# A change to a kernel

A Trainium2 kernel in raw Bass. Each change is traced through the code before it is run; then its result is given, and at the end why.

## The inputs

From the reference program:

~~~python
D_MODEL = 1024
BATCH = 1
SEQ = 512
DEPTH = 2
N_MEM = 256
HEAD_DIM = 64
ROPE_DIM = HEAD_DIM // 4
ROPE_THETA = 500000.0
RMS_EPS = 1e-6
N_TOK_HEADS = 12
N_MEM_HEADS = 4
MIX_WIDTH = (N_TOK_HEADS + N_MEM_HEADS) * HEAD_DIM
MEM_Q = N_MEM_HEADS * HEAD_DIM
D_FF = ((8 * D_MODEL // 3 + 255) // 256) * 256
Q_BLOCK = 128
DSA_KV_RANK = 128
DSA_NOPE = HEAD_DIM - ROPE_DIM
IDX_HEADS = 8
IDX_DIM = 64
DSA_TOPK_MAX = 256
DSA_COLS = [N_TOK_HEADS * HEAD_DIM, DSA_KV_RANK, ROPE_DIM,
            IDX_HEADS * IDX_DIM, IDX_DIM, IDX_HEADS, MEM_Q]
NSA_GROUPS = 2
NSA_HPG = N_TOK_HEADS // NSA_GROUPS
CMP_LEN = 32
CMP_STRIDE = 16
CMP_HIDDEN = 128
SLC_LEN = 64
SLC_TOP_MAX = 16
WIN = 512
NSA_Q_BLOCK = 64
FORCE_SCORE = 1e9
NSA_KV = NSA_GROUPS * HEAD_DIM
NSA_COLS = [N_TOK_HEADS * HEAD_DIM, NSA_KV, NSA_KV, NSA_KV, NSA_KV, NSA_KV, NSA_KV,
            N_TOK_HEADS * 3, MEM_Q]
N_A = (DEPTH + 1) // 2
N_B = DEPTH // 2
N_MIXERS = 2
N_GLA_LAYERS = (DEPTH + 1) // 2
def setup_inputs(seed=0):
    out = dict(first_inputs(seed))
    for name, value in second_inputs(seed + 1).items():
        if name != "x":
            out[name + "_2"] = value
    return out
def setup_inputs(seed=0):
    import zlib
    import numpy as np
    out = dict(_drawn_inputs(seed))
    spreads = {}
    factors = {'mem_norm': 8.0,
     'dsa_ckv_norm': 4.453,
     'nsa_cmp_pos_k': 64.0,
     'gla_b_gate_up_2': 8.0,
     'swa_sinks_2': 8.0,
     'ffn_norm': 3.913,
     'nsa_cmp_pos_v': 5.606,
     'nsa_cmp_k_w1': 4.038,
     'nsa_cmp_k_w2': 3.84}
    for name, (base, spread) in spreads.items():
        noise = np.random.default_rng([zlib.crc32(name.encode()), seed]).standard_normal(out[name].shape)
        drawn = base * np.exp(spread * noise) if base else spread * noise
        out[name] = __import__('jax').numpy.asarray(drawn.astype(out[name].dtype))
    for name, factor in factors.items():
        out[name] = (out[name] * factor).astype(out[name].dtype)
    return out
~~~

## The kernel

This version passes the check below. Parts that the changes do not touch are left out, as marked.

~~~python
from collections import namedtuple
from contextlib import ExitStack
import numpy as np
import concourse.bass as bass
from concourse import mybir
F32 = mybir.dt.float32
F32R = mybir.dt.float32r
BF16 = mybir.dt.bfloat16
I32 = mybir.dt.int32
ALU = mybir.AluOpType
ACT = mybir.ActivationFunctionType
AX = mybir.AxisListType
P = 128
SEQ, D, N_MEM, DEPTH = 512, 1024, 256, 2
KT = D // P
# ... lines 16 to 24 left out
GLA_HEADS, GLA_CHUNK = 4, 64
N_CHUNK = SEQ // GLA_CHUNK
GATE_NORM = 16.0
SWA_PAIRS = 8
# ... lines 29 to 31 left out
RING = 4
RAW = 2
AHEAD = RING - 1
# ... lines 35 to 71 left out
        for half in range(2):
# ... lines 73 to 79 left out
JOBS = plan()
# ... lines 81 to 86 left out
JOB, CHUNK, SMALL = {}, {}, {}
_chunks = _small = 0
for _name, _c in JOBS:
    CHUNK[_name], SMALL[_name] = _chunks, _small
# ... lines 91 to 102 left out
AFTER_ADD = ["mlppre0", "mixpre1", "mlppre1"]
# ... lines 104 to 114 left out
FIRST = {
# ... lines 116 to 121 left out
SWA_HEADS = 2 * SWA_PAIRS
# ... lines 123 to 129 left out
def numbered(kind):
    groups, n = [], UNIT0[kind]
    for places in groups_of(kind):
        units, start = [], 0
        for head, qt, branch in places:
            end = start + P * len(key_tiles(kind, qt))
# ... lines 136 to 139 left out
def key_tiles(kind, qt):
    if kind.startswith("mem"):
        return list(range(N_MEM // P))
    if kind == "swa":
        return [qt - 1, qt] if qt else [0]
    return list(range(qt + 1))
SWA_START = [sum(P * len(key_tiles("swa", before)) for before in range(qt)) for qt in range(TT + 1)]
# ... lines 147 to 150 left out
def program(nc, A):
    with ExitStack() as ctx:
# ... lines 153 to 156 left out
        with ExitStack() as s:
# ... lines 158 to 160 left out
            mem_hi = [sb("mem_hi0", [P, KT, N_MEM], F32R, s), mem_hi1]
            mem_lo = [sb("mem_lo0", [P, KT, N_MEM], F32R, s), mem_lo1]
# ... lines 163 to 246 left out
        with ExitStack() as s:
            sq_q = sb("sq_q", [P, KT, SEQ], where=s)
# ... lines 249 to 255 left out
            o_tok2 = sb("o_tok2", [P, TT, D], where=s)
# ... lines 257 to 264 left out
        with ExitStack() as s:
            h_hi = sb("h_hi", [P, KT, SEQ], F32R, s)
            h_lo = sb("h_lo", [P, KT, SEQ], F32R, s)
        with ExitStack() as s:
            prob_groups = sb("prob_groups", [P, 2 * 10 * P], where=s)
            probT_groups = sb("probT_groups", [P, 2 * 10 * P], where=s)
        h_room = sb("h_room", [P, 2 * KT, SEQ])
        tmp = sb("tmp", [P, 2, SEQ])
        sq = sb("sq", [P, 2, SEQ])
# ... lines 274 to 278 left out
        w_lo = sb("w_lo", [P, RING, KT * P], F32R)
# ... lines 280 to 302 left out
        def gains_at(name, k):
            return cols[:, bass.ds(GAINS.index(name) * KT + k, 1)]
        relu_l, weighed, rope_t0 = sq, [sqacc, spare], tmp
# ... lines 306 to 314 stand in the diff
            n = TT * (head % 2) + qt
            return t[:, n:n + 1]
        def of_head(t, head):
# ... lines 318 to 330 left out
        def concat_of(n):
            return (cat_hi, cat_lo) if n < 2 else (h_hi, h_lo)
# ... lines 333 to 354 left out
        hi_ready, lo_ready = sem("hi_ready"), sem("lo_ready")
# ... lines 356 to 383 left out
        q_rounded, q_split, k_rounded, k_split = sem("q_rounded"), sem("q_split"), sem("k_rounded"), sem("k_split")
        scores_ready, max_ready, probs_ready = sem("scores_ready"), sem("max_ready"), sem("probs_ready")
        masking = sem("masking")
        swa_turned, swa_moved, swa_valued, swa_out = sem("swa_turned"), [sem("swa_moved0"), sem("swa_moved1")], sem("swa_valued"), sem("swa_out")
# ... lines 388 to 392 left out
        cat_rounded, cat_split, first_query_moved = sem("cat_rounded"), sem("cat_split"), sem("first_query_moved")
# ... lines 394 to 412 left out
        def wait_product(eng, name, later=0):
            chunks = dict(JOBS)[name]
            if chunks:
                eng.wait_ge(chunks_used, CHUNK[name] + chunks + later)
            else:
                eng.wait_ge(small_done, SMALL[name] + 1)
# ... lines 419 to 489 left out
        def _(pool):
            def rest(t, per=0, i=0):
                pool.wait_ge(hi_ready, t + 1 + per * i)
                nc.gpsimd.tensor_tensor(w_lo[:, t % RING, :], w_raw[:, t % RAW, :],
                                        w_hi[:, t % RING, :].bitcast(F32), ALU.subtract).then_inc(lo_ready, 1)
            def rests(t, end):
                while t < end and t % RING:
                    rest(t)
                    t += 1
                loops = (end - t) // RING
                if loops:
                    with pool.Fori(0, loops) as i:
                        for u in range(RING):
                            rest(t + u, RING, i)
                for t in range(t + loops * RING, end):
                    rest(t)
# ... lines 506 to 512 left out
            def add_gated(k):
                units = group(1, k)
                head, first, second = units[0].head, units[0].qt, units[2].qt
# ... lines 516 to 528 left out
            def shift_sink(head):
                pool.wait_ge(max_ready, UNIT0["swa"] + TT * (head + 1))
# ... lines 531 to 534 left out
            def rests_behind(name):
                b = AFTER_ADD.index(name)
                def added(k):
                    pool.wait_ge(m_scaled, KT * b + k + 1)
                    nc.gpsimd.tensor_tensor(x[:, k, :], x[:, k, :], tmp[:, ADDED_BY_POOL.index(k), :], ALU.add).then_inc(x_added_by_pool, 1)
                def rest_of(k):
                    pool.wait_ge(gain_made, RESTS_BY_POOL * b + k + 1)
                    nc.gpsimd.tensor_tensor(h_lo[:, k, :], gained[:, k, :], h_hi[:, k, :].bitcast(F32), ALU.subtract).then_inc(post_split[1], 1)
# ... lines 543 to 547 left out
            def norms(start, names):
                for name in names:
                    end = CHUNK[FIRST[name]] + AHEAD
# ... lines 551 to 570 left out
            rests(7, 8)
            for k in range(KT):
                pool.wait_ge(mem_gained, k + 1)
                nc.gpsimd.tensor_tensor(mem_lo[1][:, k, :], memx[:, k, :], mem_hi[1][:, k, :].bitcast(F32), ALU.subtract).then_inc(mem_rest, 1)
            rests(8, 9)
# ... lines 576 to 579 left out
            end = CHUNK["wo0.0"] + AHEAD
            rests(start, end - 1)
            pool.wait_ge(q_split, 2)
# ... lines 583 to 585 left out
            rests(end - 1, end)
            start = end
            end = CHUNK["wo1.0"] + AHEAD
            for pairs, chunk in (((0, 1, 2), "gates"), ((3,), "qmem1.0"), ((4,), "wo1.0"), ((5,), "wo1.1")):
                rests(start, CHUNK[chunk] + 1)
# ... lines 591 to 593 left out
            rests(start, end - 1)
            memory_queries_scaled(1, qmem1, rstd_nsa)
            rests(end - 1, end)
            for k in range(len(groups_of("nsa"))):
# ... lines 598 to 606 stand in the diff
            rests(start, N_CHUNKS)
            for n, k in enumerate(range(BY_PE, KT - 1)):
                pool.wait_ge(m_scaled, KT * len(FOLLOWED) + LAST_ORDER.index(k) + 1)
# ... lines 610 to 613 left out
        def _(pe):
# ... lines 615 to 617 left out
            def chunk_ready(t, per=0, i=0):
                pe.wait_ge(lo_ready, t + 1 + per * i)
            def three(out, w, xs, first, last, swap=False):
                (wh, wl), (xh, xl) = w, xs
                for n, (a, b) in enumerate(((wh, xh), (wh, xl), (wl, xh))):
                    if swap:
                        a, b = b, a
                    r = nc.tensor.matmul(out, a, b, start=first and n == 0, stop=last and n == 2)
                return r
# ... lines 627 to 629 left out
            def two_after_post(names, norm):
                b, tiles = AFTER_ADD.index(norm), [(CHUNK[name], of(name)[:, :]) for name in names]
# ... lines 632 to 662 left out
            def add_scaled(post, k):
                pe.wait_ge(m_scaled, KT * SUMMED.index(post) + LAST_ORDER.index(k) + 1)
                nc.tensor.matmul(x_bank(k), ident[:, :], tmp[:, k % 2, :], start=False, stop=True).then_inc(x_summed, 1)
# ... lines 666 to 677 left out
            def column_tile(name, hs=(h_hi, h_lo), n=SEQ, last=True, norm=None, gla=False):
# ... lines 679 to 681 left out
                for k in range(0 if norm else KT):
                    if gla:
                        pe.wait_ge(go_split, k + 1)
                    r = three(of(name)[:, 0:n], slot(t, k), (hs[0][:, k, :], hs[1][:, k, :]), k == 0, last and k == KT - 1)
                if norm:
                    r = after_norm(of(name)[:, 0:n], t, hs, norm)
                if last:
                    r.then_inc(chunks_used, 1)
            def first_column_tiles():
                t = CHUNK["kx"]
                pe.wait_ge(hi_ready, t + 1)
                for k in range(KT):
                    wh, wl = slot(t, k)
                    rounded("attn0", k)
                    nc.tensor.matmul(of("kx")[:, :], wh, h_hi[:, k, :], start=k == 0, stop=False)
                    if k:
                        normed("attn0", k - 1)
                        nc.tensor.matmul(of("kx")[:, :], slot(t, k - 1)[0], h_lo[:, k - 1, :], start=False, stop=False)
                    if k == 0:
                        chunk_ready(t)
                    nc.tensor.matmul(of("kx")[:, :], wl, h_hi[:, k, :], start=False, stop=False)
                normed("attn0", KT - 1)
                nc.tensor.matmul(of("kx")[:, :], slot(t, KT - 1)[0], h_lo[:, KT - 1, :], start=False, stop=True).then_inc(chunks_used, 1)
                t = CHUNK["qidx0"]
                pe.wait_ge(hi_ready, t + 1)
                for k in range(KT):
                    nc.tensor.matmul(of("qidx0")[:, :], slot(t, k)[0], h_hi[:, k, :], start=k == 0, stop=False)
                    nc.tensor.matmul(of("qidx0")[:, :], slot(t, k)[0], h_lo[:, k, :], start=False, stop=False)
                chunk_ready(t)
# ... lines 711 to 727 stand in the diff
                bank_free(JOB[job])
                if name != "widx":
                    wait_evacuated(pe, name)
# ... lines 731 to 748 left out
            def spread(out, by_token, tiles=TT):
                for a in range(tiles):
# ... lines 751 to 760 left out
            def sum_post(name):
                job, follow, s = f"sum.{name}", name in FOLLOWED, SUMS.index(name)
                bank_free(JOB[job])
                first = name.startswith("mlppost")
# ... lines 765 to 825 left out
            def group_transposes(unit):
                pe.wait_ge(probs_ready, unit.n + 3)
                pe.wait_ge(probT_ready[unit.n % 2], unit.n // 2 + 1)
                weights = in_group(prob_groups, unit)
# ... lines 830 to 833 left out
            def group_values(units):
                if units[0].n >= 8:
                    pe.wait_ge(o_done, units[0].n - 2)
                for place, unit in enumerate(units):
                    pe.wait_ge(probT_ready[unit.n % 2], unit.n // 2 + 2)
                    weights, kts = in_group(probT_groups, unit), key_tiles(unit.kind, unit.qt)
# ... lines 840 to 912 left out
            def swa_scores(head, qt):
                if head:
                    pe.wait_ge(probs_ready, UNIT0["swa"] + TT * (head - 1) + qt + 3)
                if qt == 0:
                    pe.wait_ge(q_split, 2 * 12 + head + 1)
                kts = key_tiles("swa", qt)
                out = swa_scores_bank(qt)[:, 0:P * len(kts)]
                for part, k in enumerate(k_swa):
                    r = nc.tensor.matmul(out, q_swa[:, head, qt * P:(qt + 1) * P], k[:, head // 8, kts[0] * P:(qt + 1) * P],
                                         start=part == 0, stop=part == 1)
                r.then_inc(scores_ready, 1)
            def swa_transposes(head, half):
                pe.wait_ge(probs_ready, UNIT0["swa"] + TT * head + 2 * half + 4)
                if head:
                    pe.wait_ge(swa_moved[half], head)
                for c in range(SWA_START[2 * half], SWA_START[2 * half + 2], P):
                    to = c - SWA_START[2 * half]
                    r = nc.tensor.transpose(probT_bank[half][:, to:to + P], prob_swa[:, head % 2, c:c + P], ident[:, :])
                r.then_inc(swa_turned, 1)
            def swa_values(head):
                if head >= 2:
                    pe.wait_ge(swa_out, head - 1)
                sums = o_bank[head % 2][:, 0:TT * (HD + 1)].rearrange("p (a n) -> p a n", a=TT)
# ... lines 936 to 974 stand in the diff
                for j in range(2, 4):
                    turn_output(n, prefix, o_tok, j)
                bank_free(JOB[follow])
                chunk_ready(t)
                for k in range(KT):
                    pe.wait_ge(cat_split, KT * n + k + 1)
                    r = three(of(follow)[:, :], slot(t, k), (hs[0][:, k, :], hs[1][:, k, :]), k == 0, k == KT - 1)
                    if k + 4 < KT:
                        turn_output(n, prefix, o_tok, k + 4)
                r.then_inc(chunks_used, 1)
            def turn_output(n, prefix, o_tok, j):
                out = of(f"{prefix}.{j}")
                if n < 2:
                    outputs_there(n, j)
                if j >= 4:
                    pe.wait_ge(cat_split, KT * n + j - 3)
                for a in range(TT):
                    r = nc.tensor.transpose(out[:, a * P:(a + 1) * P], o_tok[:, a, j * P:(j + 1) * P], ident[:, :])
                r.then_inc(small_done, 1)
            def up(prefix, tiles, norm):
                n0, t0 = JOB[f"{prefix}.0"], CHUNK[f"{prefix}.0"]
                def products(u, i=0):
                    bank_free(n0 + u, 4, i)
                    chunk_ready(t0 + u, 4, i)
                    out = bank[(n0 + u) % 2][:, :]
                    for k in range(KT):
                        r = three(out, slot(t0 + u, k), (h_hi[:, k, :], h_lo[:, k, :]), k == 0, k == KT - 1)
# ... lines 1002 to 1009 left out
            def up_late(prefix, tiles, norm):
# ... lines 1011 to 1019 left out
                after_norm(tile(0), t0, (h_hi, h_lo), norm).then_inc(chunks_used, 1)
# ... lines 1021 to 1060 left out
            def turn(name):
                wait_evacuated(pe, name)
                nc.tensor.matmul(turned_bank(name)[:, :], perm[:, :], rope_tile(name)[0], start=True, stop=True).then_inc(turned, 1)
# ... lines 1064 to 1078 left out
            turn("qidx3")
# ... lines 1080 to 1095 left out
            token_tiles("mv0", 2, range(2), (mem_hi[0], mem_lo[0]))
# ... lines 1097 to 1101 left out
            nc.tensor.matmul(of("dsa_k")[:, :], w_uk[:, :], ckv_n[:, :], start=True, stop=True).then_inc(small_done, 1)
            for a in range(TT):
                r = nc.tensor.matmul(of("dsa_v")[:, a * HD:(a + 1) * HD], ckv_n[:, a * P:(a + 1) * P], w_uv[:, :], start=True, stop=True)
# ... lines 1105 to 1111 stand in the diff
                chunk_ready(t)
                for k in range(KT):
                    if k in middle:
                        query_turn(middle[k])
                    r = three(of(name)[:, :], slot(t, k), (h_hi[:, k, :], h_lo[:, k, :]), k == 0, k == KT - 1)
                r.then_inc(chunks_used, 1)
            def query_turn(j):
                pe.wait_ge(q_crossed, j + 1)
                nc.tensor.matmul(of(f"q0.{j}")[:, :], perm[:, :], tmp[:, j % 2, :], start=False, stop=True, skip_group_check=True).then_inc(q_turned, 1)
# ... lines 1121 to 1127 left out
            pe.wait_ge(q_split, 2)
            filler(6, bank[2])
            wait_evacuated(pe, "mv1")
            pe.wait_ge(k_split, 1)
            pe.wait_ge(q_split, 12)
# ... lines 1133 to 1137 left out
            for l in range(DEPTH):
                if l == 1:
# ... lines 1140 to 1198 left out
                    def first_group_scores(half):
                        if half == 0:
                            pe.wait_ge(cmp_shifted, TOK_HEADS // 2)
                            pe.wait_ge(q_split, 24)
# ... lines 1203 to 1258 left out
            def gla_states(h):
# ... lines 1260 to 1262 left out
                last = N_CHUNK - 1
                if h:
                    pe.wait_ge(state_made, last * h)
                for n in range(last):
                    o = GLA_CHUNK * (n % 2)
                    if n >= 4:
                        pe.wait_ge(state_made, last * h + n - 3)
# ... lines 1270 to 1310 left out
            for l in range(DEPTH):
                if l == 1:
# ... lines 1313 to 1335 left out
                    def third_scores():
                        wait_evacuated(pe, f"sq{KT - 2}")
# ... lines 1338 to 1341 left out
                    wait_evacuated(pe, f"sq{KT - 1}")
# ... lines 1343 to 1366 left out
        def _(act):
            following = [0]
            def split(t, per=0, i=0):
                act.wait_ge(raw_loaded[t % RAW], 16 * (t // RAW + 1) + 16 * per // RAW * i)
                if per or t >= RING:
                    act.wait_ge(chunks_used, t - RING + 1 + per * i)
                nc.scalar.activation(w_hi[:, t % RING, :], w_raw[:, t % RAW, :], ACT.Copy).then_inc(hi_ready, 1)
            def split_ahead(t):
                while following[0] <= min(t + AHEAD, N_CHUNKS - 1):
                    split(following[0])
                    following[0] += 1
            def product(name, c=None):
                n = dict(JOBS)[name]
                if n:
                    split_ahead(CHUNK[name] + n - 1)
                wait_product(act, name)
            def move(name, out, src=None, func=ACT.Copy, **how):
                product(name)
                nc.scalar.activation(out, of(name)[:, 0:SEQ] if src is None else src, func, **how).then_inc(evacuated[JOB[name] % 2], 1)
# ... lines 1386 to 1393 left out
            def round_gained(name):
                b = AFTER_ADD.index(name)
                def rounded(k):
                    wait_added(act, b, k)
                    nc.scalar.activation(h_hi[:, k, :], added_tile(k), ACT.Identity, scale=col(name, k)).then_inc(gain_rounded, 1)
# ... lines 1399 to 1420 left out
            def move_now(name, out, src=None, **how):
                wait_product(act, name)
                nc.scalar.activation(out, of(name)[:, 0:SEQ] if src is None else src, ACT.Copy, **how).then_inc(evacuated[JOB[name] % 2], 1)
# ... lines 1424 to 1451 left out
            def round_queries(kind, j, tile, heads=(0, 1), **how):
                for hh, (part, hi, _) in enumerate(both_heads(kind, j, tile)):
                    if hh not in heads:
                        continue
                    nc.scalar.activation(hi, part, ACT.Copy, **how).then_inc(q_rounded, 1)
# ... lines 1457 to 1459 left out
            def group_exponentials(unit):
# ... lines 1461 to 1463 left out
                weights = in_group(prob_groups, unit)
# ... lines 1465 to 1467 left out
            def group_move(unit):
# ... lines 1469 to 1471 left out
                weights = in_group(probT_groups, unit)
                nc.scalar.activation(weights, probT_bank[unit.n % 2][:, 0:weights.shape[1]], ACT.Copy).then_inc(probT_ready[unit.n % 2], 1)
# ... lines 1474 to 1510 left out
            def swa_exponentials(head, qts):
                for qt in qts:
                    act.wait_ge(max_ready, UNIT0["swa"] + TT * head + qt + 1)
                    if head >= 2:
                        act.wait_ge(swa_turned, 2 * (head - 2) + qt // 2 + 1)
                    weights = prob_swa[:, head % 2, SWA_START[qt]:SWA_START[qt + 1]]
                    nc.scalar.activation(weights, swa_scores_bank(qt)[:, 0:P * len(key_tiles("swa", qt))], ACT.Exp, bias=of_unit(nmax, head, qt),
                                         scale=-1.0).then_inc(probs_ready, 1)
            def swa_move(head, half):
# ... lines 1520 to 1526 stand in the diff
                act.wait_ge(sink_shifted, head + 1)
                if head >= 2:
                    act.wait_ge(swa_out, head - 1)
                nc.scalar.activation(of_head(sinkexp, head), of_head(sink_shift, head), ACT.Exp).then_inc(sink_ready, 1)
            def concat(prefix, n):
                hi, _ = concat_of(n)
                for j in range(KT):
                    name = f"{prefix}.{j}"
                    product(name)
                    nc.scalar.activation(hi[:, j, :], of(name)[:, :], ACT.Copy).then_inc(cat_rounded, 1)
            def loop(t0, steps, per, body):
                split_ahead(t0 - 1)
# ... lines 1539 to 1542 left out
                if over:
                    last = steps - 1
                    body(last, lambda u: split_ahead(t0 + per * last + u))
            def up_gated(l):
                t0 = CHUNK[f"up{l}.0"]
                def body(i, ahead):
                    for f in range(2):
# ... lines 1550 to 1552 left out
                        nc.scalar.activation(sq[:, f, :], sq[:, f, :], ACT.Silu).then_inc(silu_done, 1)
                        ahead(2 * f + 1)
                        act.wait_ge(act_made, c + 1 + 2 * i)
                        nc.scalar.activation(act_hi[:, bass.ds(2 * i + f, 1), :].rearrange("p a n -> p (a n)"), tmp[:, f, :], ACT.Copy).then_inc(act_rounded, 1)
                loop(t0, FT // 2, 4, body)
            def up_relu(l, half):
                t0, n0 = CHUNK[f"mup{l}{half}.0"], JOB[f"mup{l}{half}.0"]
                c0 = 2 * FT + HALF_FT * (2 * l + half)
                def body(i, ahead):
                    for f in range(4):
# ... lines 1563 to 1565 left out
                        nc.scalar.activation(sq[:, f % 2, :], bank[(n0 + f) % 2][:, :], ACT.Relu).then_inc(relu_done, 1)
                        act.wait_ge(act_made, c0 + f + 1 + 4 * i)
                        nc.scalar.activation(mact_hi[:, bass.ds(4 * i + f, 1), :].rearrange("p a n -> p (a n)"), tmp[:, f % 2, :], ACT.Copy).then_inc(act_rounded, 1)
                loop(t0, HALF_FT // 4, 4, body)
            def down(prefix, per_tile, step, name, src):
                t0, n0 = CHUNK[f"{prefix}.0"], JOB[f"{prefix}.0"]
                def body(i, ahead):
                    for j in range(step):
# ... lines 1574 to 1582 left out
                        nc.scalar.activation(sq[:, j % 2, :], tile, ACT.Square).then_inc(sq_done, 1)
# ... lines 1584 to 1597 left out
            def memory_hi(l):
                for k in range(KT):
                    nc.scalar.activation(mem_hi[l][:, k, :], memx[:, k, :], ACT.Identity, scale=col(f"mem{l}", k)).then_inc(mem_rounded, 1)
# ... lines 1601 to 1617 left out
            for k in range(KT):
                act.wait_ge(x_in[k], 16)
                nc.scalar.activation(h_hi[:, k, :], x[:, k, :], ACT.Identity, scale=col("attn0", k)).then_inc(gain_rounded, 1)
# ... lines 1621 to 1704 left out
            for l in range(DEPTH):
                if l == 1:
# ... lines 1707 to 1716 left out
                    def round_rotated(j):
                        act.wait_ge(roped, 8 + j)
                        round_queries("nsa", j, q1r[:, j % 2, :])
# ... lines 1720 to 1731 left out
                    product("cmp_k")
# ... lines 1733 to 1737 left out
                    product("cmp_v")
# ... lines 1739 to 1742 left out
                    r.then_inc(evacuated[JOB["cmp_v"] % 2], 1)
                    for j in range(4, 6):
                        move(f"q1.{j}", q1[:, j, :], scale=SCALE)
# ... lines 1746 to 1752 stand in the diff
                        r.then_inc(evacuated[JOB[name] % 2], 1)
# ... lines 1754 to 1759 stand in the diff
                    round_rotated(5)
                    move("qmem1.0", qmem1[:, 0, :], scale=SCALE)
                    product("gatesT")
# ... lines 1763 to 1767 left out
                concat(f"cat{l}", l)
                for j in range(KT):
                    split_ahead(CHUNK[f"wo{l}.{j}"])
                    wait_evacuated(act, f"wo{l}.{j}")
                    nc.scalar.activation(h_hi[:, j, :], x[:, j, :], ACT.Identity, scale=col(f"ffn{l}", j)).then_inc(gain_rounded, 1)
# ... lines 1773 to 1779 left out
            split_ahead(CHUNK["gk0"])
# ... lines 1781 to 1797 left out
            def gla_values(h, part):
                name, first = f"gv{h}.{part}", 2 * (part == "b")
# ... lines 1800 to 1819 left out
            for stage, h in GLA_STAGES:
# ... lines 1821 to 1824 left out
                elif stage == "keys":
                    name = f"gket{h}"
                    move(name, k_endT[:, h % 2, :, :], of(name)[:, :].rearrange("p (a n) -> p a n", a=TT))
                elif stage == "outputs":
                    if h:
                        act.wait_ge(go_rooted, h)
                    for a in range(TT):
                        act.wait_ge(go_ready, 2 * h + a // 2 + 1)
                        of_tokens = slice(a % 2 * 2 * P, (a % 2 + 1) * 2 * P)
                        nc.scalar.activation(sq[:, a // 2, of_tokens], go_bank[a // 2][:, of_tokens], ACT.Square,
# ... lines 1835 to 1839 left out
                elif stage == "split":
# ... lines 1841 to 1844 left out
            for l in range(DEPTH):
                if l == 1:
                    split_ahead(CHUNK["sk"])
                    root_late("mixpre1")
                    split_ahead(CHUNK["sv"])
                    act.wait_ge(swa_biased, 1)
                    round_keys(sk[:, :], k_swa[0])
# ... lines 1852 to 1861 stand in the diff
                        if head + 2 < SWA_HEADS:
                            swa_exponentials(head + 2, (0, 1))
                        swa_move(head + 1, 1)
# ... lines 1865 to 1874 stand in the diff
                    split_ahead(CHUNK[f"mix{l}.{j}"])
                    wait_evacuated(act, f"mix{l}.{j}")
                    square(j, f"mixpost{l}", m[:, j, :])
                name = f"mix{l}.{KT - 1}"
                product(name)
# ... lines 1880 to 1899 left out
        def _(dve):
# ... lines 1901 to 1974 left out
            def rest_of_queries(kind, j, tile, heads=(0, 1)):
                dve.wait_ge(q_rounded, 2 * (split_queries(kind)[2] + j) + 2)
                for hh, (part, hi, lo) in enumerate(both_heads(kind, j, tile)):
                    if hh not in heads:
                        continue
                    nc.vector.tensor_tensor(lo, part, hi.bitcast(F32), ALU.subtract).then_inc(q_split, 1)
# ... lines 1981 to 1998 left out
            def group_move(unit):
# ... lines 2000 to 2002 left out
                weights = in_group(probT_groups, unit)
                nc.vector.tensor_copy(weights, probT_bank[unit.n % 2][:, 0:weights.shape[1]]).then_inc(probT_ready[unit.n % 2], 1)
# ... lines 2005 to 2082 left out
            def swa_maximum(head, qt):
                dve.wait_ge(scores_ready, UNIT0["swa"] + TT * head + qt + 1)
                if head >= 2 and qt == 0:
                    dve.wait_ge(sink_shifted, head - 1)
                n = P * len(key_tiles("swa", qt))
                masked_minimum(swa_scores_bank(qt)[:, 0:n], masks_b[:, 2 * P - n:2 * P], nsinks[:, head:head + 1], TT * (head % 2) + qt)
            def swa_output(head):
                sums = o_bank[head % 2][:, 0:TT * (HD + 1)].rearrange("p (a n) -> p a n", a=TT)
                dve.wait_ge(swa_valued, head + 1)
                dve.wait_ge(sink_ready, head + 1)
                nc.vector.tensor_tensor(of_head(oscale, head), sums[:, :, HD], of_head(sinkexp, head), ALU.add).then_inc(sum_ready, 1)
                dve.wait_ge(sum_ready, head + 1)
                nc.vector.reciprocal(of_head(rinv, head), of_head(oscale, head)).then_inc(rinv_ready, 1)
# ... lines 2096 to 2104 stand in the diff
            def rest_late(name, k):
                dve.wait_ge(gain_rounded, KT * GAINED.index(name) + k + 1)
                nc.vector.scalar_tensor_tensor(h_lo[:, k, :], x[:, k, :], col(name, k), h_hi[:, k, :].bitcast(F32),
# ... lines 2108 to 2113 left out
            def up_gated(l):
                n0, t0 = JOB[f"up{l}.0"], CHUNK[f"up{l}.0"]
                with dve.Fori(0, FT // 2) as i:
                    for f in range(2):
# ... lines 2118 to 2120 left out
                        nc.vector.tensor_tensor(sq[:, f, :], bank[b % 2][:, :], rstd_late[:, :], ALU.mult).then_inc(gate_normed, 1)
# ... lines 2122 to 2124 left out
                        nc.vector.tensor_tensor(tmp[:, f, :], bank[(b + 1) % 2][:, :], rstd_late[:, :], ALU.mult).then_inc(up_normed, 1)
# ... lines 2126 to 2128 left out
                        nc.vector.tensor_tensor(tmp[:, f, :], sq[:, f, :], tmp[:, f, :], ALU.mult).then_inc(act_made, 1)
# ... lines 2130 to 2133 left out
            def up_relu(l, half):
                n0, t0 = JOB[f"mup{l}{half}.0"], CHUNK[f"mup{l}{half}.0"]
                c0, r0 = 2 * FT + HALF_FT * (2 * l + half), HALF_FT * (2 * l + half)
                with dve.Fori(0, HALF_FT // 4) as i:
                    for f in range(4):
                        b = n0 + f
                        dve.wait_ge(relu_done, r0 + f + 1 + 4 * i)
                        nc.vector.tensor_tensor(tmp[:, f % 2, :], sq[:, f % 2, :], bank[b % 2][:, :], ALU.mult).then_inc(act_made, 1)
# ... lines 2142 to 2147 left out
            def down(prefix, per_tile, step_, name, dst, add):
# ... lines 2149 to 2152 left out
                def tiles(i, last=False):
                    for j in range(step_):
# ... lines 2155 to 2170 left out
                        if name == "final":
                            dve.wait_ge(gained_sq_done, j + 1 + step_ * i)
                            dve.wait_ge(gained_sq_added, j + 2 + step_ * i)
                            nc.vector.tensor_tensor(spare[:, :], spare[:, :], tmp[:, j % 2, :], ALU.add).then_inc(gained_sq_added, 1)
# ... lines 2175 to 2247 left out
            def rest_of_rotated(j):
                dve.wait_ge(q_rounded, 2 * j + 2)
                for part, hi, lo in both_heads("dsa", j, of(f"q0.{j}")):
                    nc.vector.scalar_tensor_tensor(lo, part, SCALE, hi.bitcast(F32), ALU.mult, ALU.subtract).then_inc(q_split, 1)
# ... lines 2252 to 2265 left out
            for l in range(DEPTH):
                if l == 1:
                    inverse_late("attn1", rstd_nsa)
                    def compressed_input(name, c):
                        wait_product(dve, name)
                        nc.vector.tensor_tensor(tmp[:, c, :], of(name)[:, :], rstd_nsa[:, :], ALU.mult).then_inc(evacuated[JOB[name] % 2], 1)
# ... lines 2272 to 2336 left out
            def gla_gate(h):
# ... lines 2338 to 2351 left out
                last = cum[:, :, GLA_CHUNK - 1:GLA_CHUNK].to_broadcast([P, N_CHUNK, GLA_CHUNK])
                nc.vector.tensor_tensor(g_end[:, :].rearrange("p (n c) -> p n c", c=GLA_CHUNK), last, cum, ALU.subtract).then_inc(g_diffed, 1)
# ... lines 2354 to 2420 left out
            for l in range(DEPTH):
                if l == 1:
# ... lines 2423 to 2445 left out
                    last = KT - 1
                    for j in range(last):
                        projected(f"sq{j}", j + 2, sq_q[:, j, :], col("swa_b_q", j), SCALE)
                        if 0 < j < last - 1:
# ... lines 2450 to 2458 stand in the diff
                        if head + 2 < SWA_HEADS:
                            for qt in (0, 1):
                                swa_maximum(head + 2, qt)
                        if head >= 0:
                            swa_output(head)
                        if head + 2 < SWA_HEADS:
                            for qt in (2, 3):
# ... lines 2466 to 2476 stand in the diff
                    wait_product(dve, name)
                    if j == KT - 1:
                        dve.wait_ge(sq_done, KT * SUMS.index(f"mixpost{l}") + KT)
# ... lines 2480 to 2487 left out
                def add_normed_before(name):
# ... lines 2489 to 2492 left out
                    def scaled(k):
                        if k in ADDED_BY_POOL:
                            to = tmp[:, ADDED_BY_POOL.index(k), :]
# ... lines 2496 to 2587 left out
        for half in range(2):
# ... lines 2589 to 2596 left out
    half = ROPE // 2
# ... lines 2598 to 2651 left out
~~~

## The check

Each version is built for the chip and then run in the instruction-level simulator with its race detector on. The run must end, and the outputs must be finite and agree with the reference within bounds. A version can fail by a data race, a semaphore race, a deadlock, NaN or inf, wrong values, a read of memory that it has not written, or a refusal by the build. The simulator fills memory that was never written with NaN and refuses most reads of bytes that still belong to an earlier tile.

## Change 1, to the kernel above

~~~diff
--- before.py
+++ after.py
@@ -306,9 +306,9 @@
         prob, probT = tmp, sq
         bank = [ctx.enter_context(nc.psum_tensor(f"bank{b}", [P, SEQ], F32)) for b in range(8)]
         score_bank, probT_bank, o_bank = bank[2:4] + bank[0:2], bank[4:6], bank[6:8]
-        def swa_part(t, head, first, end):
-            start = 10 * P * (head % 2)
-            return t[:, start + SWA_START[first]:start + SWA_START[end]]
+        def swa_turned_part(head, first, end):
+            t = (tmp, sq)[head % 2]
+            return t[:, :, :].rearrange("p a n -> p (a n)")[:, SWA_START[first]:SWA_START[end]]
         def swa_scores_bank(qt):
             return (score_bank[0], score_bank[1], of(f"sq{KT - 2}"), of(f"sq{KT - 1}"))[qt]
         def of_unit(t, head, qt):
@@ -598,9 +598,7 @@
                 add_gated(k)
             start = norms(end, ["mlppre0", "mixpre1"])
             end = CHUNK["mix1.0"] + AHEAD
-            rests(start, end - 1)
-            pool.wait_ge(q_split, 36)
-            rests(end - 1, end)
+            rests(start, end)
             for head in range(SWA_HEADS):
                 shift_sink(head)
             start = norms(end, ["mlppre1"])
@@ -711,17 +709,29 @@
                 for k in range(KT):
                     r = nc.tensor.matmul(of("qidx0")[:, :], slot(t, k)[1], h_hi[:, k, :], start=False, stop=k == KT - 1)
                 r.then_inc(chunks_used, 1)
-            def token_tiles(name, chunks, tiles, hs=(h_hi, h_lo)):
+            def token_tiles(name, chunks, tiles, hs=(h_hi, h_lo), rests_last=False):
                 t = CHUNK[name]
                 assert t % RING < RING - 1
                 bank_free(JOB[name])
-                chunk_ready(t + 1)
+                if rests_last:
+                    pe.wait_ge(hi_ready, t + 2)
+                else:
+                    chunk_ready(t + 1)
                 for n, a in enumerate(tiles):
                     for k in range(KT):
                         w = [part[:, t % RING:t % RING + 2, k * P:(k + 1) * P] for part in (w_hi, w_lo)]
                         xs = (hs[0][:, k, a * P:(a + 1) * P], hs[1][:, k, a * P:(a + 1) * P])
                         out = of(name)[:, n * 2 * P:(n + 1) * 2 * P].rearrange("p (c n) -> p c n", c=2)
-                        r = three(out, w, xs, k == 0, k == KT - 1, swap=True)
+                        if rests_last:
+                            for x_part in xs:
+                                nc.tensor.matmul(out, x_part, w[0], start=k == 0 and x_part is xs[0], stop=False)
+                        else:
+                            r = three(out, w, xs, k == 0, k == KT - 1, swap=True)
+                    if rests_last:
+                        chunk_ready(t + 1)
+                        for k in range(KT):
+                            r = nc.tensor.matmul(out, hs[0][:, k, a * P:(a + 1) * P], w_lo[:, t % RING:t % RING + 2, k * P:(k + 1) * P],
+                                                 start=False, stop=k == KT - 1)
                 r.then_inc(*((chunks_used, 2) if chunks else (small_done, 1)))
             def to_tokens(name, tile):
                 job = f"{name}T"
@@ -936,39 +946,41 @@
                 for qt in range(TT):
                     if qt % 2 == 0:
                         pe.wait_ge(swa_moved[qt // 2], head + 1)
-                    weights, kts = swa_part(probT_groups, head, qt, qt + 1), key_tiles("swa", qt)
+                    weights, kts = swa_turned_part(head, qt, qt + 1), key_tiles("swa", qt)
                     for n, kt in enumerate(kts):
                         for rows in (slice(0, HD), slice(HD, P)):
                             r = nc.tensor.matmul(sums[rows, qt, :], weights[:, n * P + rows.start:n * P + rows.stop], sv[:, kt, head // 8, :],
                                                  start=n == 0, stop=n == len(kts) - 1)
                 r.then_inc(swa_valued, 1)
+            def swa_turn(j):
+                pe.wait_ge(swa_out, 2 * j + 2)
+                turn_output(2, "scat", o_tok2, j)
             def swa_round(head):
                 swa_transposes(head + 1, 0)
                 if head + 2 < SWA_HEADS:
                     for qt in (0, 1):
                         swa_scores(head + 2, qt)
                 swa_values(head)
+                if head + 2 == SWA_HEADS:
+                    swa_turn(0)
                 swa_transposes(head + 1, 1)
                 if head + 2 < SWA_HEADS:
                     for qt in (2, 3):
                         swa_scores(head + 2, qt)
             def swa_concat():
                 t = CHUNK["mix1.0"]
-                def turn(j):
-                    pe.wait_ge(swa_out, 2 * j + 2)
-                    turn_output(2, "scat", o_tok2, j)
-                turn(0)
-                turn(1)
+                swa_turn(1)
+                pe.wait_ge(swa_moved[0], SWA_HEADS)
+                swa_turn(2)
                 swa_values(SWA_HEADS - 1)
-                turn(2)
-                turn(3)
+                swa_turn(3)
                 bank_free(JOB["mix1.0"])
                 chunk_ready(t)
                 for k in range(KT):
                     pe.wait_ge(cat_split, KT * 2 + k + 1)
                     r = three(of("mix1.0")[:, :], slot(t, k), (h_hi[:, k, :], h_lo[:, k, :]), k == 0, k == KT - 1)
                     if k + 4 < KT:
-                        turn(k + 4)
+                        swa_turn(k + 4)
                 r.then_inc(chunks_used, 1)
             def concat(n, prefix, kind, units, follow, hs):
                 o_tok, t = output_of(kind), CHUNK[follow]
@@ -1105,7 +1117,7 @@
             r.then_inc(small_done, 1)
             for j in range(2):
                 memory_keys(1, j)
-            token_tiles("mv1", 2, range(2), (mem_hi[1], mem_lo[1]))
+            token_tiles("mv1", 2, range(2), (mem_hi[1], mem_lo[1]), rests_last=True)
             def query_tile(j, middle={}):
                 name = f"q0.{j}"
                 t = CHUNK[name]
@@ -1520,7 +1532,7 @@
                 act.wait_ge(swa_turned, 2 * head + half + 1)
                 if head >= 2:
                     act.wait_ge(swa_valued, head - 1)
-                weights = swa_part(probT_groups, head, 2 * half, 2 * half + 2)
+                weights = swa_turned_part(head, 2 * half, 2 * half + 2)
                 columns = SWA_START[2 * half + 2] - SWA_START[2 * half]
                 nc.scalar.activation(weights, probT_bank[half][:, 0:columns], ACT.Copy).then_inc(swa_moved[half], 1)
             def sink_exponential(head):
@@ -1746,7 +1758,7 @@
                         round_rotated(j - 4)
                     act.wait_ge(inverse_ready, INVERSES.index("inv.attn1") + 1)
                     def values(name, first):
-                        product(name)
+                        wait_product(act, name)
                         for n in range(2):
                             src = of(name)[:, n * 2 * P:(n + 1) * 2 * P].rearrange("p (b n) -> p b n", b=4)
                             r = nc.scalar.activation(v_nsa[:, first + n, :, 0:HD], src, ACT.Identity, scale=inv_root[:, first + n:first + n + 1])
@@ -1754,6 +1766,7 @@
                     values("vsw.a", 0)
                     round_rotated(2)
                     values("vsw.b", 2)
+                    split_ahead(CHUNK["vsw.b"] + 1)
                     round_rotated(3)
                     move("gates", diag[:, :], scale=-1.0)
                     round_rotated(4)
@@ -1852,10 +1865,9 @@
                     split_ahead(CHUNK["sq0"])
                     move("svT", sv[:, :, :, 0:HD], of("svT")[:, :].rearrange("p (a l n) -> p a l n", a=TT, l=2))
                     for j in range(KT - 1):
-                        split_ahead(CHUNK[f"sq{j}"])
+                        split_ahead(CHUNK[f"sq{j + 1}"])
                         act.wait_ge(swa_biased, j + 3)
                         round_queries("swa", j, sq_q[:, j, :])
-                    split_ahead(CHUNK[f"sq{KT - 1}"])
                     swa_exponentials(0, range(TT))
                     for head in range(-1, SWA_HEADS - 1):
                         swa_move(head + 1, 0)
@@ -1865,10 +1877,9 @@
                         if head + 2 < SWA_HEADS:
                             swa_exponentials(head + 2, (2, 3))
                         sink_exponential(head + 1)
-                        if head == 0:
+                        if head in (1, 3):
                             act.wait_ge(swa_biased, KT + 2)
-                            round_queries("swa", KT - 1, sq_q[:, KT - 1, :])
-                    act.wait_ge(swa_valued, SWA_HEADS)
+                            round_queries("swa", KT - 1, sq_q[:, KT - 1, :], [head // 2])
                     concat("scat", 2)
                 call(ACT.Sqrt)
                 for j in range(KT - 1):
@@ -2096,9 +2107,9 @@
                 dve.wait_ge(rinv_ready, INVERTED + head + 1)
                 inverse = of_head(rinv, head).unsqueeze(2).to_broadcast([P, TT, HD])
                 nc.vector.tensor_tensor(o_tok2[:, :, head * HD:head * HD + HD], sums[:, :, 0:HD], inverse, ALU.mult).then_inc(swa_out, 1)
-            def concat(prefix, n):
+            def concat(prefix, n, js=range(KT)):
                 hi, lo = concat_of(n)
-                for j in range(KT):
+                for j in js:
                     name = f"{prefix}.{j}"
                     dve.wait_ge(cat_rounded, KT * n + j + 1)
                     nc.vector.tensor_tensor(lo[:, j, :], of(name)[:, :], hi[:, j, :].bitcast(F32), ALU.subtract).then_inc(cat_split, 1)
@@ -2450,9 +2461,7 @@
                             rest_of_queries("swa", j - 1, sq_q[:, j - 1, :])
                     swa_maximum(0, 0)
                     swa_maximum(0, 1)
-                    rest_of_queries("swa", last - 2, sq_q[:, last - 2, :], [0])
                     swa_maximum(0, 2)
-                    rest_of_queries("swa", last - 2, sq_q[:, last - 2, :], [1])
                     scaled_by_root(f"sq{last}", sq_q[:, last, :])
                     swa_maximum(0, 3)
                     for head in range(-1, SWA_HEADS):
@@ -2466,11 +2475,12 @@
                                 swa_maximum(head + 2, qt)
                         if head == -1:
                             biased(last + 2, sq_q[:, last, :], col("swa_b_q", last), SCALE)
-                        elif head in (0, 1):
-                            rest_of_queries("swa", last - 1, sq_q[:, last - 1, :], [head])
-                        elif head in (2, 3):
-                            rest_of_queries("swa", last, sq_q[:, last, :], [head - 2])
-                    concat("scat", 2)
+                        elif head < 6:
+                            j = last - 2 + head // 2
+                            rest_of_queries("swa", j, sq_q[:, j, :], [head % 2])
+                        elif head == SWA_HEADS - 2:
+                            concat("scat", 2, range(2))
+                    concat("scat", 2, range(2, KT))
                 zero_sum(f"mixpost{l}")
                 for j in range(KT):
                     name = f"mix{l}.{j}"
~~~

### Trace

1. The hunks, in diff order.
   - `swa_part(probT_groups, ...)` becomes `swa_turned_part`, a view of `tmp` (even heads) or `sq` (odd heads).
   - The pool loses `pool.wait_ge(q_split, 36)` before its last rest.
   - `token_tiles` gains `rests_last`, which waits `hi_ready` first and `lo_ready` later.
   - `swa_values` reads the new view. `swa_turn(0)` moves into round 14, and `swa_turn(2)` moves before `swa_values(15)` behind `swa_moved[0]`.
   - mv1 uses `rests_last`, and `swa_move` writes the new view.
   - The nsa `values` drops its splits; one `split_ahead(CHUNK["vsw.b"] + 1)` follows.
   - Act splits for `sq{j + 1}` one tile earlier. Tile 7 is rounded at heads 1 and 3, and the `swa_valued` 16 wait is gone.
   - DVE `concat` takes `js`. The remainders of tiles 5, 6, 7 go to heads 0..5, and scat tiles 0, 1 to head 14.

2. Size and type of the new view. `SWA_START` is 0, 128, 384, 640, 896. `tmp` and `sq` are `[P, 2, SEQ]`, which is 1024 fp32 columns, so 896 fit. Both take the default dtype, as `probT_groups` did. ScalarE may write SBUF and TensorE may read it.

3. Does another user of `tmp` or `sq` overlap the heads? Before: Pool's `added(k)` reads `tmp` for mixpre1, but its x feeds the gained tiles, the projections, the queries and the scores, so it ends before the first `swa_move(0, 0)`, which waits `swa_turned`. The last squares in `sq` are those of mlppost0, and their sum is needed for the x that mixpre1 reads. During: the printed DVE work in the loop writes score banks, `o_tok2`, `sq_q`, the query remainders, `h_lo` and small columns. After: `square(j, "mixpost1")` waits for mix1.j, which PE computes after `swa_values(15)`. The bodies of `biased` and `masked_minimum` are left out; their printed arguments name neither buffer.

4. Reuse between heads. Head 0 fills `tmp`, head 1 `sq`, head 2 `tmp` again behind `act.wait_ge(swa_valued, 1)`. Head 8 waits 7 and head 15 waits 14, which is values(13), the last reader of `sq`. The old two-slot protocol covers the new slots.

5. Is the dropped wait `swa_valued` 16 needed? `h_hi` covers bytes 0 to 16383 of the room, and the old `probT_groups` covered 10240 to 20479, so the wait kept values(15) apart from the concat writes. That buffer is now unused by swa. `prob_groups` at 0 to 10239 may still back `prob_swa`. Act passes `swa_move(15, 1)`, which waits `swa_turned` 32, before `concat`; all transposes have then read `prob_swa`. `sv` is filled before the last query projections read h, so it cannot lie in h. Closed.

6. Does `swa_turn(0)` in round 14 overwrite live scores? Its bank assignment is left out. The old code turned 0 and 1 with nothing pending for values(14)'s output, so bank 6 is not theirs, and mix1.0 takes a bank of 0/1. The new `swa_moved[0]` 16 wait fits scat.2 in bank 4, hence scat.0 and scat.1 in banks 2 and 3. Bank 2 held head 15, qt 0; `swa_transposes(15, 0)` waits `probs_ready` base + 64, where unit qt 1 of head 15 ends (60 + 1 + 3). That exponential is over, and PE reaches the turn afterwards. `swa_turn(1)` in bank 3 is covered too. For scat.3 in bank 5, `swa_values(15)` has waited `swa_moved[1]` 16.

7. Can the tail stall? PE does values(14), turn(0) (`swa_out` 2), transposes(15, 1), turn(1), waits `swa_moved[0]` 16, turn(2) (`swa_out` 6), values(15) (`swa_out` 14). Act does move(15, 0) and move(15, 1), needing `swa_valued` 14 and `swa_turned` 32, then sink 15, then concat. DVE puts out head 14 and waits `cat_rounded` 17 and 18, needing only turns 0, 1 and Act. It then does head 15 behind `swa_valued` 16. Turn(4) waits `cat_split` 17, turn(7) `swa_out` 16. No cycle.

8. Query remainders. The loop gives tiles 0..4, so `q_split` is 24 + 10 = 34. Heads 0, 1 give tile 5 (35, 36), heads 2, 3 tile 6, heads 4, 5 tile 7 (40). Scores of head 10 wait 35 in round 8; head 15 waits 40 in round 13. At head 4 DVE needs both roundings of tile 7. Act issued them at heads 1 and 3, after work needing only `sink_shifted` 5 and `swa_out` 3, so they arrive. `q_rounded` keeps tile order.

9. The removed pool wait. Would rest(end-1) overwrite a live `w_lo` slot? It waits `hi_ready` t+1, and Act's split for t waited `chunks_used` t-3, so the slot's last reader has finished. Keeping the wait would block the sinks that DVE needs for head 3, since q_split 36 now comes in iteration 1. Its absence adds no race.

10. Earlier splits in the query loop. `split(sq{j + 1} + 3)` waits `chunks_used` = `CHUNK[sq{j + 1}]`, meaning tile j is finished. The following `swa_biased` j+3 needs that anyway. For j = 6 this reaches the same final split as before, so nothing new can block.

11. `rests_last`. `hi_ready` t+2 covers both `w_hi` chunks, and `chunk_ready(t + 1)` precedes the first `w_lo` read. For each tile `start` is set only at k = 0 on `xs[0]` and `stop` at k = 7 of the rest. The three product families match `three(..., swap=True)`. mem parts 1 were already read by `memory_keys(1, j)`; its waits are left out, but it uses the same tensors.

12. vsw splits. The q1.5 move splits to its chunk + 3. With vsw next, its two chunks are included, so PE can finish vsw.b; the later split restores the same point. The job list is left out; the Pool's bounds (gates, qmem1.0, wo1.0) agree with that order.

13. Forecast: a pass. The riskiest new access is Act writing `h_hi` before values(15) ends. It is closed by moving the turned weights to `tmp`/`sq`. Residual doubt lies in the hidden bank map and the hidden users of `tmp`.

Verdict before the run: it passes the check (chance of passing: 84 in 100).

### Result

The version passed the check. It also gave the right result on a Trainium2 chip.

## Why change 1 passed

A near version failed with a data race:

~~~text
RaceCondition: Single-core race (core 0)
WRITE(h_lo) without proper synchronization with prior op READ(probT_groups) which is PE instruction #9821, but this WRITE is only synchronized with PE instructions through #9808.
Prior Instruction I-9125 :  PE Matmult out=[dt.float32@bank7_set+65:[[512, 64], [1, 65]]] in=[dt.float32@sv_set+195:[[520, 128], [1, 65]], dt.float32@probT_groups_set+1536:[[2560, 128], [1, 64]]] start_tensor_calc=False stop_tensor_calc=True tile_size=(128, 64) tile_position=(0, 0) 
[cut]
~~~

From that version to this one:

~~~diff
--- before.py
+++ after.py
@@ -307,7 +307,7 @@
         bank = [ctx.enter_context(nc.psum_tensor(f"bank{b}", [P, SEQ], F32)) for b in range(8)]
         score_bank, probT_bank, o_bank = bank[2:4] + bank[0:2], bank[4:6], bank[6:8]
-        def swa_part(t, head, first, end):
-            start = 10 * P * (head % 2)
-            return t[:, start + SWA_START[first]:start + SWA_START[end]]
+        def swa_turned_part(head, first, end):
+            t = (tmp, sq)[head % 2]
+            return t[:, :, :].rearrange("p a n -> p (a n)")[:, SWA_START[first]:SWA_START[end]]
         def swa_scores_bank(qt):
             return (score_bank[0], score_bank[1], of(f"sq{KT - 2}"), of(f"sq{KT - 1}"))[qt]
@@ -947,5 +947,5 @@
                     if qt % 2 == 0:
                         pe.wait_ge(swa_moved[qt // 2], head + 1)
-                    weights, kts = swa_part(probT_groups, head, qt, qt + 1), key_tiles("swa", qt)
+                    weights, kts = swa_turned_part(head, qt, qt + 1), key_tiles("swa", qt)
                     for n, kt in enumerate(kts):
                         for rows in (slice(0, HD), slice(HD, P)):
@@ -1533,5 +1533,5 @@
                 if head >= 2:
                     act.wait_ge(swa_valued, head - 1)
-                weights = swa_part(probT_groups, head, 2 * half, 2 * half + 2)
+                weights = swa_turned_part(head, 2 * half, 2 * half + 2)
                 columns = SWA_START[2 * half + 2] - SWA_START[2 * half]
                 nc.scalar.activation(weights, probT_bank[half][:, 0:columns], ACT.Copy).then_inc(swa_moved[half], 1)
~~~

The easiest place to break is the concat that now starts before `swa_values(15)` has ended. `act.wait_ge(swa_valued, SWA_HEADS)` is gone, and DVE runs `concat("scat", 2, range(2))` after head 14.

`prob_groups` and `probT_groups` take 10240 bytes each per partition. `h_hi` takes 16384, so `h_lo` begins at byte 16384. Head 15 used the odd half of `probT_groups`, bytes 15360 to 18943 of its 896 columns, which meets `h_lo` tiles 0 and 1.

The near version's message fits. Its read starts at element 1536, byte 10240 + 6144 = 16384, the first byte of `h_lo`. Its output `bank7` +65 is an odd head at `qt` 1, and `sv` +195 is `kt` 1 with `head // 8` = 1. The head is likely 15, and the write is likely DVE's `lo[:, 0, :]`; the message prints neither. `cat_rounded` 17 carries the order of turn(0), not of those matmuls.

Only `swa_turned_part` and its two uses differ. They put the turned weights in `tmp` and `sq`, so the early writes share no bytes with them. `swa_valued` at `head - 1` guards the reuse two heads later. In the original kernel the removed Act wait held back `cat_rounded`, and so DVE; DVE's whole `concat` also came after `swa_output(15)`, which waits `swa_valued` 16. The rule that unordered overlapping accesses race comes from the message; the addresses come from the code.

The trace in hindsight. The forecast was right. Step 5 decided it: the buffer that the removed wait protected is no longer used.

Step 13, "The riskiest new access is Act writing `h_hi`": the message names `h_lo`. `h_hi` tiles 0 to 2 end at byte 6143, below `probT_groups` at 10240.

Step 8, "after work needing only `sink_shifted` 5 and `swa_out` 3": Act also needs `max_ready` up to base + 24, `swa_turned` 10 and `swa_valued` 3.

Step 9, "the sinks that DVE needs for head 3": the old wait would block at head 2, whose maximum needs `sink_shifted` 1 before `q_split` 35.

Steps 3, 6 and 12 rested on left-out lines, as did the place of `sv` in step 5. The pass settles the doubts about the bank map and `tmp`.

To carry over. When a wait before a concat is removed and its work starts earlier, compute the byte ranges of buffers from sibling scopes that share space, and check the remainder tiles written by DVE as well as the rounded tiles written by Act.
